# A change to a kernel

A Trainium2 kernel in Tile. Each change is traced through the code before it is run; then its result is given, and at the end why.

## The inputs

From the reference program:

~~~python
D_MODEL = 1024
BATCH = 1
SEQ = 1024
DEPTH = 1
HEAD_DIM = 64
ROPE_THETA = 10000.0
EPS = 1e-6
ATTN_SCALE = HEAD_DIM ** -0.5
Q_BLOCK = 128
DSA_HEADS = 8
DSA_Q_RANK = 256
DSA_KV_RANK = 128
IDX_HEADS = 8
IDX_DIM = 64
IDX_SCALE = IDX_HEADS ** -0.5 * IDX_DIM ** -0.5
DSA_TOPK_MAX = 256
NSA_HEADS = 8
NSA_KV_HEADS = 2
NSA_GROUP = NSA_HEADS // NSA_KV_HEADS
CMP_BLOCK = 32
CMP_STRIDE = 16
SLC_BLOCK = 64
SLC_COUNT = 16
WINDOW = 512
FORCE_BONUS = 1e4
MIX_WIDTH = DSA_HEADS * HEAD_DIM + NSA_HEADS * HEAD_DIM
IN_SIZES = (DSA_Q_RANK, DSA_KV_RANK, IDX_DIM, IDX_HEADS,
            NSA_HEADS * HEAD_DIM, 3 * 2 * NSA_KV_HEADS * HEAD_DIM, NSA_HEADS * 3)
IN_WIDTH = sum(IN_SIZES)
MEM_LEN = 256
XATTN_HEADS = 4
XATTN_HEAD_DIM = 128
D_FF = 4 * D_MODEL
kernel_name = "hybrid_dsa_nsa_memory_block"
~~~

The reference program's inputs, by name, type and shape:

~~~text
x: float32 [1, 1024, 1024]
mem: float32 [1, 256, 1024]
norm1_g: float32 [1, 1024]
w_in: float32 [1, 1024, 1760]
dsa_cq_g: float32 [1, 256]
dsa_ckv_g: float32 [1, 128]
w_dsa_uq: float32 [1, 256, 512]
w_dsa_ukv: float32 [1, 128, 128]
w_idx_q: float32 [1, 256, 512]
idx_k_ln_g: float32 [1, 64]
idx_k_ln_b: float32 [1, 64]
dsa_qn_g: float32 [1, 64]
dsa_kn_g: float32 [1, 64]
nsa_cmp_pe: float32 [1, 2, 32, 64]
w_nsa_cmp: float32 [1, 2, 32, 64, 64]
nsa_qn_g: float32 [1, 64]
nsa_kn_g: float32 [1, 3, 64]
w_out: float32 [1, 1024, 1024]
norm2_g: float32 [1, 1024]
mem_norm_g: float32 [1, 1024]
w_xq: float32 [1, 1024, 512]
w_xk: float32 [1, 1024, 512]
w_xv: float32 [1, 1024, 512]
xq_norm_g: float32 [1, 128]
xk_norm_g: float32 [1, 128]
w_xo: float32 [1, 512, 1024]
norm3_g: float32 [1, 1024]
w_ff_in: float32 [1, 1024, 4096]
w_ff_out: float32 [1, 4096, 1024]
~~~

## The kernel

This version passes the check below. Parts that the changes do not touch are left out, as marked.

~~~python
import math
from contextlib import ExitStack, contextmanager
import numpy as np
import concourse.bass as bass
import concourse.tile as tile
from concourse import mybir
F32 = mybir.dt.float32
F32R = mybir.dt.float32r
BF16 = mybir.dt.bfloat16
U32 = mybir.dt.uint32
I32 = mybir.dt.int32
I16 = mybir.dt.int16
U16 = mybir.dt.uint16
AF = mybir.ActivationFunctionType
ALU = mybir.AluOpType
AX = mybir.AxisListType
BF = mybir.dt.np(BF16)
PSUM = bass.MemoryType.PSUM
DRAM = bass.MemoryType.DRAM
P = 128
L = 1024
DM = 1024
NT = L // P
PARTS = ((0, 4), (4, 4))
EPS = 1e-6
BIG = 1e30
TOPK = 256
IDX_SCALE = 8 ** -0.5 * 64 ** -0.5
XSCALE = 128 ** -0.5
NCMP = 63
KG = 2
NS = 4
G = 3
RINGS = {
    "p1": {"x4": 4, "st": 2, "relu": 4, "wraw": 4, "whi": 6, "wlo": 6, "c8": 4, "c4": 2, "kraw": 5},
    "p2": {"x4": 3, "relu": 3, "wlo": 4, "c8": 3, "c4": 1, "kraw": 4},
    "dn": {"b4": 4, "h": 12, "relu": 4, "wraw": 2, "whi": 4, "wlo": 4},
    "res": {"b4": 4, "g": 2},
    "d2": {"b4": 4, "xo": 2, "h": 8, "relu": 4, "wraw": 6, "whi": 8, "wlo": 8},
    "d4": {"w": 2, "hh": 10, "hl": 10},
    "d3": {"h": 12, "relu": 2, "wraw": 3, "whi": 9, "wlo": 9},
}
PSUMS = {"p1": {"D": 4, "M": 3, "C": 1}, "main": {"S": 2, "PT": 2, "PV": 1, "D": 2, "M": 1}}
TAGS = {"p1": ("D", "M", "C"), "p2": ("D", "M", "D"), "dn": ("D", "M"), "d2": ("S", "PT"), "d3": ("D", "M")}
PLAN_HEAD = ("ag", "av")
PLAN_MAIN = ("ag",)
PLAN_TAIL = ("av",)
SLC, WIN, DSA, IDX = 0, 2, 4, 5
CF = 64
CMP_WITH = (WIN, SLC)
_INS = ["x", "mem", "w_dsa_ukv", "w_ff_out", "norm2_g", "mem_norm_g", "xk_norm_g", "norm3_g"]
def shape_constants():
    half = 32
    inv = (10000.0 ** (-(np.arange(half, dtype=np.float32) / np.float32(half)).astype(np.float64))).astype(np.float32)
    ang = (np.arange(L, dtype=np.float32)[:, None] * inv[None, :]).astype(np.float64)
    cos, sin = np.cos(ang).astype(np.float32), np.sin(ang).astype(np.float32)
    c2 = np.concatenate([cos, cos], 1)
    s2 = np.concatenate([-sin, sin], 1)
    end = np.minimum(np.arange(64) * 16 + 31, L - 1)
    i = np.arange(P)
    masks = np.zeros((P, 640), np.float32)
    masks[:, :128] = np.where(i[None, :] > i[:, None], 0.0, BIG)
    masks[:, 512:] = np.where(i[None, :] <= i[:, None], 0.0, BIG)
    tt = np.arange(L).reshape(NT, P)
    n = np.arange(64)
    cm = np.where((n[None, None, :] * 16 + 31 <= tt[:, :, None]) & (n < NCMP), 0.0, BIG).astype(np.float32)
    return {
        "c_ident": np.eye(P, dtype=np.float32),
        "c_trig": np.ascontiguousarray(np.concatenate([cos, s2], 1).reshape(NT, P, 96).transpose(1, 0, 2)),
        "c_ctab": np.tile(np.stack([c2[end], s2[end]], 1), (2, 1, 1)),
        "c_masks": masks.astype(BF),
        "c_cmask": np.ascontiguousarray(cm.transpose(1, 0, 2)).astype(BF),
    }
W_IN_CHUNKS = {4: [(968, 256)], 0: [(0, 256)], 1: [(256, 200), (1736, 24)], 5: [(1224, 256)], 6: [(1480, 256)],
               2: [(456, 256)], 3: [(712, 256)]}
TILED = ("w_out", "w_xq", "w_xk", "w_xv", "w_xo", "w_dsa_uq", "w_idx_q", "w_ff_in")
ROWS = ("dsa_cq_g", "dsa_ckv_g", "nsa_kn_g1", "nsa_kn_g1", "nsa_kn_g2", "nsa_kn_g2", "dsa_kn_g", "idx_k_ln_g", "idx_k_ln_b",
        "dsa_qn_g", "nsa_qn_g", "nsa_kn_g0", "xq_norm_g")
# ... lines 79 to 94 left out
TC_ARGS = {"schedule_with_timeline_sim": True}
PACES = (1.5, 1.35, 1.35, 1.75, 1.75)
REST = 70.0
def drain(gen):
    for _ in gen:
        pass
# ... lines 101 to 114 left out
def until_first(ga, ta, gb, tb):
    da = db = 0.0
    while True:
        if da * tb <= db * ta:
            w = next(ga, None)
            if w is None:
                return
            da += w
        else:
            db += next(gb, None) or tb
        yield
# ... lines 126 to 130 left out
        held = part > len(projected)
# ... lines 132 to 151 left out
def chain(*gens):
    for x in gens:
        yield from x
def alternate(*streams):
    streams = list(streams)
    i = 0
    while streams:
        i %= len(streams)
        w = next(streams[i], None)
        if w is None:
            streams.pop(i)
        else:
            i += 1
            yield w
def take(gen, amount):
    done = 0.0
    while done < amount:
        w = next(gen, None)
        if w is None:
            return
        done += w
        yield w
def build(nc, tc, I, C, out):
    v, s, g, te = nc.vector, nc.scalar, nc.gpsimd, nc.tensor
    ctx = ExitStack()
    W = {n: I[n][0] for n in I}
    cst = ctx.enter_context(tc.tile_pool(name="cst", bufs=1))
    dr = ctx.enter_context(tc.tile_pool(name="dr", bufs=1, space=DRAM))
    psum = {"pool": None, "n": None}
    at_pool = tc.tile_pool(name="at", bufs=1, side="right", reuse_waits="tile")
    at = at_pool.__enter__()
    sp_pool = tc.tile_pool(name="sp", bufs=1, side="right", reuse_waits="tile")
    srow = sp_pool.__enter__()
    pre_pool = tc.tile_pool(name="pre", bufs=1, reuse_waits="tile")
    pre = pre_pool.__enter__()
    p1_pool, p1_psum = tc.tile_pool(name="p1", bufs=1, reuse_waits="tile"), tc.tile_pool(name="ps1", bufs=1, space=PSUM)
    p1 = p1_pool.__enter__()
    psum.update(pool=p1_psum.__enter__(), n=PSUMS["p1"])
    def pst(tag, shape):
        return psum["pool"].tile(shape, F32, tag=tag, name="ps" + tag, bufs=psum["n"][tag],
                                 padded_shape=[P, 512 // int(np.prod(shape[2:]))] + list(shape[2:]))
    def ring(pool, tag, shape, dt=F32):
        n = RINGS[pool.name if isinstance(pool.name, str) else "dn"][tag]
        return pool.tile(shape, dt, tag=tag, name=tag, bufs=n)
    def row(ap):
        return ap[None, :]
    def const(name, shape, pool=cst):
        t = pool.tile(shape, F32, tag=name, name=name)
        nc.sync.dma_start(t, C[name])
        return t
    def const16(name, shape):
        t = at.tile(shape, BF16, tag=name, name=name)
        nc.sync.dma_start(t, C[name])
        return t
    def rows_of(dst, o):
        nc.sync.dma_start(dst, C["rows"][:, o:o + dst.shape[-1]].to_broadcast(list(dst.shape)))
    def swap(x):
        return halves(x)[..., ::-1, :]
    def halves(x):
        if len(x.shape) == 2:
            return x.rearrange("p (j i) -> p j i", j=2)
        return x.rearrange("p h (j i) -> p h j i", j=2)
    def mm(o, a, b, start, stop):
        te.matmul(o, a, b, start=start, stop=stop)
    def small(pool, tag, w, dt=F32, bufs=2, p=P):
        return pool.tile([p, w], dt, tag=tag, name=tag, bufs=bufs)
    late = {}
    gains = {"norm1_g": at.tile([P, DM // P], F32, tag="g1", name="g1")}
    nc.scalar.dma_start(gains["norm1_g"], C["norm1_gT"])
    ident = cst.tile([P, P], F32, tag="c_ident", name="c_ident")
    r1 = at.tile([P, NT], F32, tag="r1", name="r1")
    consts = cst.tile([P, 2], F32, tag="consts", name="consts")
    mhalf, ones = consts[:, 0:1], consts[:, 1:2]
    v.memset(mhalf, -0.5)
    v.memset(ones, 1.0)
    def rsqrt_of(pool, ss, n, w, tag):
        ms = small(pool, tag + "ms", w)
        v.tensor_scalar(ms, ss, 1.0 / n, EPS, op0=ALU.mult, op1=ALU.add)
        r = small(pool, tag + "r", w)
        g.tensor_tensor(r, ms, mhalf[:, 0:1].to_broadcast([P, w]), op=ALU.pow)
        return r
    def split_ps(src, hi, lo, by=None):
        if by is None:
            late["round"] = s.activation(hi, src, AF.Copy).ins
            late["split"] = v.tensor_tensor(lo, src, hi, op=ALU.subtract).ins
        else:
            s.activation(hi, src, AF.Identity, scale=by)
            v.scalar_tensor_tensor(lo, src, by, hi, op0=ALU.mult, op1=ALU.subtract)
    def factor(pool, x_t, junk, r):
        s.activation(junk, x_t, AF.Square)
        part_ = small(pool, "nrd", P)
        v.tensor_reduce(part_, junk.rearrange("p k c -> p c k"), axis=AX.X, op=ALU.add)
        ss = pst("M", [P, 1])
        mm(ss, part_, ones, True, True)
        ms = small(pool, "nms", 1)
        v.tensor_scalar(ms, ss, 1.0 / DM, EPS, op0=ALU.mult, op1=ALU.add)
        g.tensor_tensor(r, ms, mhalf, op=ALU.pow)
    def split_x(x_t, xs):
        s.activation(xs[0], x_t, AF.Copy)
        v.tensor_tensor(xs[1], x_t, xs[0], op=ALU.subtract)
    plan = {"i": 0, "w": PLAN_MAIN}
    def split_w(raw, hi, lo, by=None, gain=None):
        h, l = by or plan["w"][plan["i"] % len(plan["w"])]
        plan["i"] += 0 if by else 1
        if gain is not None:
            for k in range(raw.shape[1]):
                s.activation(hi[:, k, :], raw[:, k, :], AF.Identity, scale=gain[:, k:k + 1])
            for k in range(raw.shape[1]):
                v.scalar_tensor_tensor(lo[:, k, :], raw[:, k, :], gain[:, k:k + 1], hi[:, k, :],
                                       op0=ALU.mult, op1=ALU.subtract)
            return
        if h == "a":
            s.activation(hi, raw, AF.Copy)
        elif h == "v":
            v.tensor_copy(hi, raw)
        else:
            g.tensor_scalar(hi, raw, 1.0, 1.0, op0=ALU.mult, op1=ALU.mult)
        (v if l == "v" else g).tensor_tensor(lo, raw, hi, op=ALU.subtract)
    def load_w(pool, shape, *srcs, gain=None):
        raw = ring(pool, "wraw", shape)
        for dst, src in srcs:
            nc.sync.dma_start(dst(raw), src)
        hi, lo = ring(pool, "whi", shape, F32R), ring(pool, "wlo", shape, F32R)
        split_w(raw, hi, lo, None, gain)
        return hi, lo
    made, behind = {}, []
    def keep_behind(n):
        while len(behind) > n:
            for dst, src in behind.pop(0):
                nc.sync.dma_start(dst, src.bitcast(F32))
    def keep_split(key, ws):
        kept = [dr.tile(list(w.shape), F32, tag=f"W{a}{key[0]}_{key[1]}", name=f"W{a}{key[0]}_{key[1]}") for a, w in enumerate(ws)]
        made[key] = kept
        behind.append(list(zip(kept, ws)))
        keep_behind(4)
    ORDER = {4: (0, 1), 0: (2, 0), 1: (1, 2), 5: (0, 1), 6: (2, 0), 2: (1, 2), 3: (1, 2)}
    def load_split(pool, chunk, h):
        where = ORDER[chunk][h]
        got = []
        for k in (2 * h, 2 * h + 1):
            srcs = made[chunk, k]
            if where == 0:
                both = pre.tile([P, 2, KG, 256], F32R, tag="w", name="w", bufs=2)
                ws = [both[:, a] for a in range(2)]
            elif where == 1:
                ws = [pre.tile(list(src.shape), F32R, tag="w1", name="w1", bufs=4) for src in srcs]
# ... lines 298 to 304 left out
    def load_whole(pool, shape, *srcs):
        wholes["i"] += 1
        if pool.name == "p2" and wholes["i"] % 2 == 0:
            raw = pre.tile(shape, F32, tag="w1", name="w1", bufs=4)
        else:
            raw = ring(pool, ("whi", "wlo")[wholes["i"] % 2], shape)
        for dst, src in srcs:
            nc.sync.dma_start(dst(raw), src)
        return [raw]
    turns = {"i": 0}
    banks = {}
    def bank(pool, shape):
        turns["i"] += 1
        tags = banks[pool.name]
        return pst(tags[turns["i"] % len(tags)], shape)
    def to_T(pool, x_t, xs, nk, tags=None):
        for c in range(0, nk, 4):
            m = min(4, nk - c)
            turns["i"] += 1
            tag = tags[turns["i"] % len(tags)] if tags else TAGS[pool.name][1]
            pt = pst(tag, [P, m, P])
            for j in range(m):
                te.transpose(pt[:, j, :], x_t[:, (c + j) * P:(c + j + 1) * P], ident)
            if len(xs) == 2:
                split_ps(pt, xs[0][:, c:c + m, :], xs[1][:, c:c + m, :])
            elif c % 8 == 0:
                s.activation(xs[0][:, c:c + m, :], pt, AF.Copy)
            else:
                v.tensor_copy(xs[0][:, c:c + m, :], pt)
    def norm_T2(pool, x_t, gb, xs, tags=None):
        ss = small(pool, "nss", 1)
        s.activation(xs[0], x_t.rearrange("p (k c) -> p k c", c=P), AF.Square, accum_out=ss)
        r = rsqrt_of(pool, ss, DM, 1, "n")
        for c in range(0, DM, 512):
            xn = ring(pool, "relu", [P, 512])
            v.scalar_tensor_tensor(xn, x_t[:, c:c + 512], r[:, 0:1], gb[c // 512], op0=ALU.mult, op1=ALU.mult)
            to_T(pool, xn, [x[:, c // P:c // P + 4] for x in xs], 4, tags)
    def tile_of(wsrc, k0, kn, parts, chunk=None):
        if chunk is not None:
            return C[f"{wsrc}{chunk}"][k0 // KG]
        (c0, n), = parts
        if isinstance(wsrc, str):
            return C[wsrc][c0 // n, k0 // KG]
        return wsrc[k0 * P:(k0 + kn) * P, c0:c0 + n].rearrange("(k p) n -> p k n", p=P)
    LAST_FIRST = (4, 5, 6, 7, 0, 1, 2, 3)
    def weights(pool, xs, nk, wsrc, parts, chunk=None, ks=None, gain=None):
        w = sum(n for _, n in parts)
        if chunk is not None and (chunk, 0) in made:
            for h in range(nk // KG // 2):
                yield from load_split(pool, chunk, h)
            return
        for k0 in (ks or range(nk))[::KG]:
            kn = min(KG, nk - k0)
            srcs = [(lambda r: r, tile_of(wsrc, k0, kn, parts, chunk))]
            by = None if gain is None else gain[:, k0:k0 + kn]
# ... lines 360 to 362 left out
            for k in range(kn):
                yield [x[:, k, :] for x in ws]
    def gemm(pool, xs, nk, nt, wsrc, chunks, consume, begun=None, keep=None, ks=None, gain=None):
        for ci, parts in enumerate(chunks):
            w = sum(n for _, n in parts)
            gr = begun[ci] if begun and ci < len(begun) else list(
                weights(pool, xs, nk, wsrc, parts, None if keep is None else keep + ci, ks, gain))
            for t in range(nt):
                pt = pst(TAGS[pool.name][0], [P, w])
                for i, k in enumerate(ks or range(nk)):
                    if len(xs) == 1:
                        mm(pt, xs[0](t, k), gr[i][0], i == 0, i == nk - 1)
                        continue
                    wh, wl = gr[i]
                    xh, xl = xs[0](t, k), xs[1](t, k)
                    mm(pt, xh, wh, i == 0, False)
                    mm(pt, xh, wl, False, False)
                    mm(pt, xl, wh, False, i == nk - 1)
                consume(ci, t, pt)
                yield nk * (5 - len(xs)) * w / 2400.0
    def row_by_row(pool, xs, nk, nt, wsrc, chunks, consume):
        gs = [list(weights(pool, xs, nk, wsrc, parts)) for parts in chunks]
        for t in range(nt):
            for ci, (parts, gr) in enumerate(zip(chunks, gs)):
                yield from gemm(pool, [lambda _, k, x=x, t=t: x(t, k) for x in xs], nk, 1, wsrc, [parts],
                                lambda c, u, pt, ci=ci, t=t: consume(ci, t, pt), [gr])
    def xT(pool, nt, whole=False):
        parts = [pool.tile([P, DM // P, nt * P], F32 if whole else F32R, tag="x" + n, name="x" + n)
                 for n in ("h" if whole else "hl")]
        return (parts, [lambda t, k, x=x: x[:, k, t * P:(t + 1) * P] for x in parts],
                lambda t: [x[:, :, t * P:(t + 1) * P] for x in parts])
    def gain(pool, src, tag="x4"):
        gb = ring(pool, tag, [P, DM])
        nc.sync.dma_start(gb, row(src).to_broadcast([P, DM]))
        return gb
    def gain2(pool, src):
        gs = [ring(pool, "h", [P, 512]) for _ in range(2)]
        for i, gb in enumerate(gs):
            nc.sync.dma_start(gb, row(src[i * 512:(i + 1) * 512]).to_broadcast([P, 512]))
        return gs
    qraw = [[[dr.tile([P, n, 256], F32, tag=f"q{k}{t}{c}", name=f"q{k}{t}{c}") for c in range(2)] for t, n in PARTS]
            for k in range(3)]
    oT_dr = [[dr.tile([P, 4, P], F32, tag=f"o{t}{c}", name=f"o{t}{c}") for c in range(2)] for t in range(NT)]
    KX = [[dr.tile([P, 2, 256], F32R, tag=f"KX{a}{c}", name=f"KX{a}{c}") for c in range(2)] for a in range(2)]
    VX = [[dr.tile([P, 2, 256], F32R, tag=f"VX{a}{c}", name=f"VX{a}{c}") for c in range(2)] for a in range(2)]
    x2_dr = [dr.tile([P, DM], F32, tag=f"x2{t}", name=f"x2{t}") for t in range(NT)]
    ahead = {}
    def load_x(t):
        ahead[t] = small(srow, "S", L, bufs=NS).rearrange("p (k c) -> p k c", c=P)
        return nc.sync.dma_start(ahead[t], C[f"x_T{t}"])
    def norm_ahead(pool):
# ... lines 414 to 430 left out
    def constants():
        sm = pre.tile([P, 960], F32, tag="sm", name="sm")
        ctab = sm[:, 832:960].rearrange("p (a d) -> p a d", d=64)
        rows_of(sm[:, 0:832], 0)
        nc.sync.dma_start(ctab, C["c_ctab"])
        v.tensor_tensor(ctab[:, 0, :], ctab[:, 0, :], qg[:, 2, :], op=ALU.mult)
        v.tensor_tensor(ctab[:, 1, :], ctab[:, 1, :], qgs[:, 2, :], op=ALU.mult)
        return sm
    def project(pool, part, late, st):
# ... lines 440 to 443 left out
        if not whole:
            def w_in_of(chunk):
                return weights(pool, xf, DM // P, "w_in", W_IN_CHUNKS[chunk], chunk, None, gains["norm1_g"])
# ... lines 447 to 451 left out
            for t in range(1, nt):
                load_x(t)
            nc.sync.dma_start(ident, C["c_ident"])
            late["next"] = list(w_in_of(0))
            yield 1.0
# ... lines 457 to 467 left out
        KT = []
# ... lines 469 to 473 left out
        def stage_q(k, c, t, pt):
            if t == 0:
                qst[:] = [ring(pool, "x4" if whole else "c8" if k == 0 else "st", [P, nt, 256])]
            if k != 1 and t % 2 == part:
                late["evicted"] = v.tensor_copy(qst[0][:, t, :], pt).ins
            elif k == 1:
                s.activation(qst[0][:, t, :], pt, AF.Identity, scale=r1[:, t0 + t:t0 + t + 1])
            else:
                s.activation(qst[0][:, t, :], pt, AF.Copy)
            if t == nt - 1:
                nc.sync.dma_start(qraw[k][part][c], qst[0])
        def consume(ci, t, pt):
            T = t0 + t
# ... lines 487 to 510 left out
            if ci == 4:
# ... lines 512 to 515 left out
                for a in range(4):
                    te.transpose(p2[:, a, :], kd[:, a, :, :].rearrange("p b d -> p (b d)"), ident)
                for kv in range(2):
                    src = p2[:, kv * 2:kv * 2 + 2, :]
                    s.activation(KT[kv][0:64, :, t * P:(t + 1) * P], src[0:64], AF.Copy)
                    v.tensor_copy(KT[kv][64:128, :, t * P:(t + 1) * P - 1], src[64:128, :, 1:])
            if ci in (5, 6):
                b = ci - 5
                V = st["V"][b]
# ... lines 525 to 527 left out
        def w_in(chunks, first, begun=None):
            return gemm(pool, xf, DM // P, nt, "w_in", chunks,
                        lambda ci, t, pt: consume(ci + first, t, pt), begun and [begun], first, None, gains["norm1_g"])
        def consume_kv(ci, t, pt):
            s.activation(kraw[t][:, DSA, :], pt[:, :64], AF.Copy)
            split_ps(pt[:, 64:128], st["Vd"][:, t0 + t, 0, :], st["Vd"][:, t0 + t, 1, :])
        def k_prep():
            for t in range(nt):
                T = t0 + t
# ... lines 537 to 552 left out
                for h0, hn in ((0, 4), (4, 2)):
                    p2 = pst("M", [P, hn, P])
                    for h in range(hn):
                        te.transpose(p2[:, h, :], kd[:, h0 + h, :, :].rearrange("p b d -> p (b d)"), ident)
                    dst = st["K"][:, h0:h0 + hn, CF + T * P:CF + (T + 1) * P]
                    s.activation(dst, p2, AF.Copy)
                    v.tensor_tensor(dst[64:128], p2[64:128], dst[64:128], op=ALU.subtract)
                for u in range(4 if part + t == 0 else 0):
# ... lines 561 to 573 left out
        if whole:
            wkv = [[pool.tile([P, P], F32, tag="wkv", name="wkv")]]
# ... lines 576 to 584 left out
        if not whole:
            late["q"] = pre.tile([P, 4, 64], F32, tag="q", name="q")
            nc.sync.dma_start(late["q"], qraw[1][0][0][:, 0, :].rearrange("p (h d) -> p h d", d=64))
            keep_behind(0)
        def up(k, name):
            xs = [lambda t, k, c=c: c[:, t, k, :] for c in cq]
            chunks = [[(0, 256)], [(256, 256)]]
            begun = [list(weights(pool, xs, 2, name, parts)) for parts in chunks] if whole else None
            return gemm(pool, xs, 2, nt, name, chunks, lambda ci, t, pt: stage_q(k, ci, t, pt), begun)
# ... lines 594 to 598 left out
    def compress(pool, part, KT, pe, st, ctab):
        t0, nt = PARTS[part]
        m0, nm = t0 * 8, nt * 8
        for kv in range(2):
# ... lines 603 to 610 left out
            if part == 0:
                b1 = small(pool, "cb1", 1, p=64)
                s.activation(b1, cp[64:128, 1, nm:n], AF.Copy)
                v.tensor_tensor(cb, cp[0:64, 0, nm:n], b1, op=ALU.add)
            cT = st["cT"][kv]
            s.activation(cT[:, :, m0:m0 + nm], cp[0:64, :, 0:nm], AF.Identity, bias=cb[:, 0:1])
            c1 = ring(pool, "relu", [P, 2, nm])[0:64]
            s.activation(c1, cp[64:128, :, 0:nm], AF.Copy)
            skip = 1 if part == 0 else 0
            dst = cT[:, :, m0 + skip - 1:m0 + nm - 1]
            v.tensor_tensor(dst, dst, c1[:, :, skip:], op=ALU.add)
            p2 = pst("M", [P, P])
            if kv == 0:
                te.transpose(p2[:, 0:64], cT.rearrange("p a n -> p (a n)"), ident[0:64, 0:64])
                ta = ring(pool, "relu", [P, 6, 64])
                ss = small(pool, "kcss", 1)
                s.activation(ta[:, 0, :], p2[:, 0:64], AF.Copy)
                s.activation(ta[:, 1, :], p2[:, 0:64], AF.Square, accum_out=ss)
                r = rsqrt_of(pool, ss, 64, 1, "kc")
# ... lines 630 to 634 left out
                p3 = pst("M", [P, 2, 64])
                te.transpose(p3.rearrange("p a n -> p (a n)"), kcd.rearrange("p a n -> p (a n)"), ident)
                h0 = CMP_WITH[part]
                Kc = st["K"][:, h0:h0 + 2, 0:CF]
                s.activation(Kc, p3, AF.Copy)
                v.tensor_tensor(Kc[64:128], p3[64:128], Kc[64:128], op=ALU.subtract)
            else:
                Vc = st["Vc"][part] = at.tile([P, 2, 2, 64], F32R, tag="Vc", name="Vc", bufs=len(PARTS))
                c2 = ring(pool, "relu", [P, 2, 2, 64])[0:64]
                v.tensor_copy(c2, cT[:, :, None, :].to_broadcast([64, 2, 2, 64]))
                for gg in range(2):
                    te.transpose(p2[:, gg * 64:(gg + 1) * 64], c2[:, gg, :, :].rearrange("p b n -> p (b n)"), ident[0:64, 0:64])
                split_ps(p2.rearrange("p (a d) -> p a d", a=2), Vc[:, :, 0, :], Vc[:, :, 1, :])
            yield 1.0
    def part_of(t):
        return max(i for i, (a, _) in enumerate(PARTS) if a <= t)
    def q_rows(aw, t, kind, hg):
        part = part_of(t)
        if aw is None:
            q = late["q"]
            room = small(srow, "S", L, bufs=NS)
            ta, tb = [room[:, c:c + 256].rearrange("p (h d) -> p h d", d=64) for c in (0, 256)]
            qd = room[:, 512:].rearrange("p (h b d) -> p h b d", h=4, b=2)
            tab = pre.tile([P, 2, 64], F32, tag="qt", name="qt")
# ... lines 659 to 665 left out
        if kind == 2:
            A, B = cos[:, t, None, None, :].to_broadcast([P, 4, 2, 32]), sin[:, t, :]
        else:
            g.tensor_tensor(halves(tab[:, 0, :]), halves(qg[:, kind, :]), cos[:, t, None, :].to_broadcast([P, 2, 32]), op=ALU.mult)
            g.tensor_tensor(tab[:, 1, :], sin[:, t, :], qgs[:, kind, :], op=ALU.mult)
            A, B = halves(tab[:, 0, :])[:, None, :, :].to_broadcast([P, 4, 2, 32]), tab[:, 1, :]
# ... lines 672 to 682 left out
    def q_prep(aw, t, kind, hg):
        qd = late.pop("qd") if "qd" in late else q_rows(aw, t, kind, hg)
        own = ("iqh", "iql", 1) if kind == 2 else ("qh", "ql", 2)
        qh = aw.tile([P, 4, P], F32R, tag=own[0], name=own[0], bufs=own[2])
        ql = aw.tile([P, 4, P], F32R, tag=own[1], name=own[1], bufs=own[2])
        p2 = pst("PT", [P, 4, P])
        for h in range(4):
            te.transpose(p2[:, h, :], qd[:, h, :, :].rearrange("p b d -> p (b d)"), ident)
        split_ps(p2, qh, ql)
        return qh, ql
    def chunks_of(n, ahead=False):
        if n <= (3 if ahead else 4):
            return [(0, n)]
        if ahead and n == 8:
            return [(0, 2), (2, 3), (5, 3)]
        a = n // 2 if ahead else (n + 1) // 2
        return [(0, a), (a, n - a)]
# ... lines 700 to 742 left out
                s.activation(step, over, AF.Sign, bias=nd)
                s.activation(c, step, AF.Identity, scale=-0.5 * (1 << b), bias=c)
                yield 0.1
        last = small(aw, "tkm", 1)
        v.tensor_scalar(last, th[:, 1:2], -1.0, None, op0=ALU.mult)
        v.tensor_scalar(mask, hi, low, None, op0=ALU.is_gt)
        v.scalar_tensor_tensor(mask, lo, last, mask, op0=ALU.is_gt, op1=ALU.add, accum_out=cnt)
        v.tensor_scalar(cnt, cnt, -1.0, float(TOPK), op0=ALU.mult, op1=ALU.add)
        eq = hi.bitcast(BF16)
        v.tensor_scalar(lo, lo, last, None, op0=ALU.is_equal)
        v.scalar_tensor_tensor(eq, hi, low, lo, op0=ALU.is_equal, op1=ALU.mult)
        v.tensor_tensor_scan(lo, eq, eq, 0.0, op0=ALU.add, op1=ALU.bypass)
        v.scalar_tensor_tensor(eq, lo, cnt[:, 0:1], eq, op0=ALU.is_le, op1=ALU.mult)
        v.tensor_tensor(mask, mask, eq, op=ALU.add)
        v.tensor_scalar(mask, mask, 1.0, -BIG, op0=ALU.subtract, op1=ALU.mult)
        st["dm"][t] = mask
        yield 0.1
    def scores(aw, qh, ql, K, kt0, nk, mask, gate, ahead=None):
        sums = small(aw, "sums", 2)
        Ss = []
        for hh in range(2):
            S = small(srow, "S", L, bufs=NS)[:, :nk * P]
            mn = small(aw, "mn", 3, bufs=4)
            for i, (c, n) in enumerate(chunks_of(nk, ahead is not None)):
                f = CF if ahead and i == 0 else 0
                sp = pst("S", [P, f + n * P])
                mv = K(kt0 + c, kt0 + c + n, f)
                mm(sp, qh[hh], mv, True, False)
                mm(sp, ql[hh], mv, False, True)
                if f:
                    ahead(hh, sp[:, 0:f])
                sp = sp[:, f:]
                dst = S[:, c * P:(c + n) * P]
                m = mask(c, n)
                low, so_far = mn[:, i:i + 1], mn[:, i - 1:i] if i else None
                if m is None:
                    v.tensor_scalar(dst, sp, 1.0, so_far, op0=ALU.mult, op1=ALU.min, accum_out=low)
                else:
                    v.tensor_tensor_reduce(out=dst, in0=sp, in1=m, scale=1.0, scalar=so_far if i else 3e38,
                                           op0=ALU.add, op1=ALU.min, accum_out=low)
            s.activation(S, S, AF.Exp, bias=low, scale=-1.0, accum_out=sums[:, hh:hh + 1])
            Ss.append(S)
        v.reciprocal(sums, sums)
        for hh in range(2):
            g.tensor_scalar(Ss[hh], Ss[hh], sums[:, hh:hh + 1], 1.0 if gate is None else gate[:, hh:hh + 1],
                            op0=ALU.mult, op1=ALU.mult)
        return Ss
    def values(aw, pv, Ss, V, kt0, nk, first, last):
        for c in range(0, nk, 2):
            n = min(2, nk - c)
            p2 = pst("PT", [P, n, 2, P])
            for j in range(n):
                for hh, S in enumerate(Ss):
                    te.transpose(p2[:, j, hh, :], S[:, (c + j) * P:(c + j + 1) * P], ident)
            ph = aw.tile([P, 2, 2, P], F32R, tag="ph", name="ph", bufs=2)[:, :n]
            pl = aw.tile([P, 2, 2, P], F32R, tag="pl", name="pl", bufs=2)[:, :n]
            split_ps(p2, ph, pl)
            for j in range(n):
                kt = c + j
                vv = V(kt0 + kt)
                mm(pv, vv, ph[:, j], first and kt == 0, False)
                mm(pv, vv, pl[:, j], False, last and kt == nk - 1)
    def finish(aw, t, c, pv):
        oc = small(aw, "oc", 256)[0:64].rearrange("p (h q) -> p h q", h=2)
        s.activation(oc, pv[64:128], AF.Copy)
        v.tensor_tensor(oc, pv[0:64], oc, op=ALU.add)
        nc.sync.dma_start(oT_dr[t][c // 4][:, c % 4, :].rearrange("(h d) q -> d h q", h=2), oc)
    def pair(qh, ql, p):
        i = 2 * p
        return [qh[:, i + a, :] for a in range(2)], [ql[:, i + a, :] for a in range(2)]
    def causal_mask(t):
        return lambda c, n: causal[:, 512 - n * P:] if c + n == t + 1 else None
    def gate_of(st, t, h0, n, br):
        return st["gi"][:, t, :].rearrange("p (h b) -> p h b", b=3)[:, h0:h0 + n, br]
    def nsa(aw, st, t):
        kt0 = max(0, t - 4)
        def win_mask(c, n):
            if kt0 + c + n == t + 1:
                return causal[:, 512 - n * P:]
            return window[:, :n * P] if c == 0 and t >= 4 else None
        def cmp_probs(hg, p):
            S = small(aw, "cS", P, bufs=1).rearrange("p (h n) -> p h n", h=2)
            S2 = small(aw, "cS2", 2 * P, bufs=1).rearrange("p (h b n) -> p h b n", h=2, b=2)
            mn, sums = small(aw, "cmn", 2), small(aw, "csum", 2)
            gate = gate_of(st, t, hg * 4 + 2 * p, 2, 0)
            def head(h, sp):
                v.tensor_tensor_reduce(out=S[:, h, :], in0=sp, in1=cmask[:, t, :], scale=1.0, scalar=1e29,
                                       op0=ALU.add, op1=ALU.min, accum_out=mn[:, h:h + 1])
                s.activation(S[:, h, :], S[:, h, :], AF.Exp, bias=mn[:, h:h + 1], scale=-1.0,
                             accum_out=sums[:, h:h + 1])
            def gated():
                v.tensor_scalar(sums, sums, 1e-30, None, op0=ALU.max)
                v.reciprocal(sums, sums)
                for h in range(2):
                    g.tensor_scalar(S2[:, h], S[:, h, None, :].to_broadcast([P, 2, 64]), sums[:, h:h + 1],
                                    gate[:, h:h + 1], op0=ALU.mult, op1=ALU.mult)
                return S2
            return head, gated
        def cmp_values(pv, hg, S):
            p2 = pst("PT", [P, 2, P])
            for h in range(2):
                te.transpose(p2[:, h, :], S[:, h].rearrange("p b n -> p (b n)"), ident)
            ph = aw.tile([P, 2, 2, P], F32R, tag="ph", name="cph", bufs=2)[:, 0]
            s.activation(ph, p2, AF.Copy)
            v.tensor_tensor(ph[64:128], p2[64:128], ph[64:128], op=ALU.subtract)
            mm(pv, st["Vc"][part_of(t)][:, hg, :, :].rearrange("p l d -> p (l d)"), ph, True, False)
        branches = {SLC: (0, causal_mask(t)), WIN: (kt0, win_mask)}
        with_cmp = CMP_WITH[part_of(t)]
        for hg in range(2):
            units = []
            for p in range(2):
                acc = []
                for h0 in sorted(branches, key=lambda x: x != with_cmp):
                    b, (kt, mk) = h0 // 2, branches[h0]
                    nk, first = t + 1 - kt, h0 == with_cmp
                    def sc(q, h0=h0, b=b, kt=kt, mk=mk, nk=nk, hg=hg, p=p, first=first):
                        head, gated = cmp_probs(hg, p) if first else (None, None)
                        Ss = scores(aw, *pair(*q, p), lambda c, e, f: st["K"][:, h0 + hg, CF - f + c * P:CF + e * P], kt, nk,
                                    mk, gate_of(st, t, hg * 4 + 2 * p, 2, b + 1), head)
                        return Ss, gated() if first else None
                    def va(Ss, b=b, kt=kt, nk=nk, hg=hg, p=p, acc=acc, first=first):
                        Ss, cS = Ss
                        if first:
                            acc.append(pst("PV", [P, 2, P]))
                            cmp_values(acc[0], hg, cS)
                        values(aw, acc[0], Ss, lambda k: st["V"][b][:, k, hg, :, :].rearrange("p l d -> p (l d)"),
                               kt, nk, False, not first)
                        if not first:
                            finish(aw, t, 4 + hg * 2 + p, acc[0])
                    units.append((0.25 * nk + 0.3 * first, sc, 0.45 * nk + 0.9 * first, va))
            yield (lambda hg=hg: q_prep(aw, t, 1, hg)), units
    def dsa(aw, st, t):
        for hg in range(2):
            units = []
            for p in range(2):
                def sc(q, p=p):
                    mk = causal_mask(t)
                    if t >= 2:
                        mk = lambda c, n: st["dm"][t][:, c * P:(c + n) * P]
                    return scores(aw, *pair(*q, p), lambda c, e, f: st["K"][:, DSA, CF + c * P:CF + e * P], 0, t + 1, mk, None)
                def va(Ss, hg=hg, p=p):
                    pv = pst("PV", [P, 2, P])
                    values(aw, pv, Ss, lambda k: st["Vd"][:, k, :, :].rearrange("p l d -> p (l d)"), 0, t + 1, True, True)
                    finish(aw, t, hg * 2 + p, pv)
                units.append((0.25 * (t + 1), sc, 0.45 * (t + 1), va))
            yield (lambda hg=hg: q_prep(aw, t, 0, hg)), units
    def attention(aw, st):
        groups = [(t, x) for t in range(NT) for x in chain(nsa(aw, st, t), dsa(aw, st, t))]
        q = groups[0][1][0]()
        late = None
        for i, (t, (_, units)) in enumerate(groups):
            nq = None
            for j, (ws, sc, wv, va) in enumerate(units):
                Ss = sc(q)
                done = t if late is None else late[3]
                yield done, ws
                if late is not None:
                    late[1](late[2])
                    yield done, late[0]
                late = (wv, va, Ss, t)
                if j == len(units) // 2 - 1 and i + 1 < len(groups):
                    nq = groups[i + 1][1][0]()
                    yield t, 0.7
            q = nq
        late[1](late[2])
        yield NT, late[0]
    def tile_work(t):
        return 4 * (1.2 + 0.7 * (t + 1) + 0.7 * min(t + 1, 5)) + 4 * 0.7 * (t + 1) + 2.8
    def attend(aw, st):
        main = attention(aw, st)
        held = []
        def of_tile(t):
            while True:
                x = held.pop() if held else next(main, None)
                if x is None:
                    return
                if x[0] > t:
                    held.append(x)
                    return
                yield x[1]
        for t in range(NT):
            if t + 1 in [a for a, _ in PARTS[1:]]:
                yield t, None
            n = {0: 2, 1: 3, 2: NT}.get(t, t + 1)
            side = index_mask(aw, st, n) if n < NT else iter(())
            for w in beside(of_tile(t), tile_work(t), side, 8 * 0.15 * (n + 1) + 3.4):
                yield t, w
        for x in main:
            yield x
    def memory(pool):
        rows = [[ring(pool, "relu", [P, 512]) for c in range(2)] for t in range(2)]
        xkg = ring(pool, "wraw", [P, P])
        mT = [ring(pool, "b4", [P, 4, 2 * P]) for _ in range(2)]
        xf = [lambda t, k: mT[k // 4][:, k % 4, t * P:(t + 1) * P]]
        def norms():
            both = pool.tile([P, 2, DM], F32, tag="xh", name="xh")
# ... lines 939 to 958 left out
        def consume_v(ci, t, pt):
            hl = ring(pool, "relu", [P, 2, 256], F32R)
            split_ps(pt, hl[:, 0, :], hl[:, 1, :])
            for a in range(2):
                g.dma_start(VX[a][ci][:, t, :], hl[:, a, :])
        def consume_k(ci, t, pt):
            raw = ring(pool, "relu", [P, 2, P])
            s.activation(raw, pt.rearrange("p (h d) -> p h d", d=P), AF.Copy)
            sq = ring(pool, "relu", [P, 2, P])
            s.activation(sq, raw, AF.Square)
# ... lines 969 to 979 left out
    def residual_add(x2):
        def add_to(ci, t, pt):
            w = pt.shape[-1]
            dst = x2[t][:, ci * w:(ci + 1) * w]
            v.tensor_tensor(dst, pt, dst, op=ALU.add)
        return add_to
    def norm_of(*a):
        norm_T2(*a)
        yield 1.0
    def heads(pool, nt, xo_of, stepwise=False):
        kx, pts, items, prs = {}, {}, [], {}
        def consume_q(ci, t, pt):
            if t == 0:
                kx["k", ci] = stored(KX, ci)
            items.append(memory_item(ci, t, pt))
            next(items[-1])
            if not stepwise and (ci, t) == (1, nt - 1):
                drain(steps())
# ... lines 998 to 1012 left out
        def stored(src, ci):
            hl = [ring(pool, "h", [P, 2, 256], F32R) for _ in range(2)]
            for a in range(2):
                g.dma_start(hl[a], src[a][ci])
            return hl
# ... lines 1018 to 1050 left out
        def memory_values(ci, us):
# ... lines 1052 to 1054 left out
            for h in range(2):
                p2 = pst(TAGS[pool.name][1], [P, 2, n])
                for k in range(2):
                    for i, t in enumerate(us):
                        te.transpose(p2[:, k, i * P:(i + 1) * P], prs[ci, t][:, h, k * P:(k + 1) * P], ident)
                ph, pl = ring(pool, "h", [P, 2, n], F32R), ring(pool, "h", [P, 2, n], F32R)
                split_ps(p2, ph, pl)
                split.append((ph, pl))
            pv = pst(TAGS[pool.name][0], [P, 2, n])
            for h, (ph, pl) in enumerate(split):
# ... lines 1065 to 1072 left out
            else:
                s.activation(dst[0], pv, AF.Copy)
        return consume_q, steps()
    def between(pool, t0, nt, x2s, keep, res=None, room=None):
# ... lines 1077 to 1118 left out
            def add_to(ci, t, pt):
                cs = slice(ci * 256, (ci + 1) * 256)
                v.tensor_tensor(kept[t][:, cs], pt, x2[t][:, cs], op=ALU.add)
# ... lines 1122 to 1129 left out
    def four_tiles(pool, x2, made):
        four = [[(c * 256, 256)] for c in range(4)]
        room = pool.tile([P, 4, DM], F32, tag="xl", name="xl")
# ... lines 1133 to 1147 left out
        def add(t):
            return lambda ci, _, pt: residual_add(x2)(ci, t, pt)
        def rows_out(t, first=None):
            yield from gemm(pool, begin(t), 8, 1, "w_out", four, add(t), first, None, LAST_FIRST)
        def normed(t):
            return norm_of(pool, x2[t], gb2, xt_of(t))
        def memory_heads(t0):
            if t0 == 0:
                xo = room[:, 2].rearrange("p (k n) -> p k n", k=4)
                xo_of = lambda ci: xo[:, ci * 2:ci * 2 + 2, :]
            else:
                xs = [ring(pool, "h", [P, 2, 2 * P]) for _ in range(2)]
                xo_of = lambda ci: xs[ci]
            consume_q, made["steps", t0] = heads(pool, 2, lambda ci: [xo_of(ci)], True)
            yield from gemm(pool, [lambda t, k: xf[0](t0 + t, k)], 8, 2, "w_xq", [[(0, 256)], [(256, 256)]], consume_q)
            rows = [lambda t, k: xo_of(k // 2)[:, k % 2, t * P:(t + 1) * P]]
            made["xo", t0] = gemm(pool, rows, 4, 2, "w_xo", four, lambda ci, t, pt: residual_add(x2)(ci, t0 + t, pt))
# ... lines 1165 to 1184 left out
    def pre_norms(pool, made, x2s):
        made["x"] = xT(pool, 4)
        made["g"] = gain2(pool, W["norm3_g"])
        for t in range(2):
            yield from norm_of(pool, x2s[t], made["g"], made["x"][2](t))
    def mlp(pool, t0, nt, x2s, made):
# ... lines 1191 to 1193 left out
        def other_norms():
            for t in range(2, nt):
                norm_T2(pool, x2[t], made["g"], xt_of(t))
                yield 1.0
        def feature(pt, gr, f, cols):
            fs = slice(f * P, (f + 1) * P)
            for k in range(8):
                wh, wl = gr[k]
                mm(pt[:, cols], wh[:, fs], xh[:, k, cols], k == 0, False)
                mm(pt[:, cols], wl[:, fs], xh[:, k, cols], False, False)
                mm(pt[:, cols], wh[:, fs], xl[:, k, cols], False, k == 7)
        def first_half(pts, gr):
            for f in range(2):
                feature(pts[f], gr, f, slice(0, 2 * P))
                yield 1.3 * 2
        banks[pool.name] = ("D", "D", "M")
        for f4 in range(8):
            hs = []
            for f2 in range(2):
# ... lines 1213 to 1221 left out
                for f in range(2):
# ... lines 1223 to 1226 left out
                    s.activation(r, r, AF.Square)
                    hh, hl = ring(pool, "h", [P, nt * P], F32R), ring(pool, "h", [P, nt * P], F32R)
                    g.tensor_scalar(hh, r, 1.0, 1.0, op0=ALU.mult, op1=ALU.mult)
                    g.tensor_tensor(hl, r, hh, op=ALU.subtract)
                    hs.append((hh, hl))
                    yield 1.3 * (2 if pts else nt)
            for c in range(2):
                gr = []
                for k in range(4):
                    r0 = (f4 * 4 + k) * P
                    gr.append(load_w(pool, [P, 512], (lambda r: r, W["w_ff_out"][r0:r0 + P, c * 512:(c + 1) * 512])))
                for t in range(nt):
                    pt = bank(pool, [P, 512])
                    ts_ = slice(t * P, (t + 1) * P)
                    for f in range(4):
                        hh, hl = hs[f]
                        wh, wl = gr[f]
                        mm(pt, hh[:, ts_], wh, f == 0, False)
                        mm(pt, hh[:, ts_], wl, False, False)
                        mm(pt, hl[:, ts_], wh, False, f == 3)
                    add_to(c, t, pt)
# ... lines 1248 to 1251 left out
    def mlp_tail(pool, res, x2s, t0, gb3, before_rest, open_wide):
        x2 = {}
        (xh, xl), _, xt_of = xT(pool, 4)
        def start(t):
            if t0 + t in x2s:
                x2[t] = x2s[t0 + t]
            else:
                x2[t] = ring(res, "b4", [P, DM])
                nc.sync.dma_start(x2[t], x2_dr[t0 + t])
            norm_T2(pool, x2[t], gb3, xt_of(t), ("M", "PT") if t > 1 else None)
# ... lines 1262 to 1283 left out
        def down(pt, hs, ws, us):
            for f, ((hh, hl), (wh, wl)) in enumerate(zip(hs, ws)):
                mm(pt, hh[:, us], wh, f == 0, False)
                mm(pt, hh[:, us], wl, False, False)
                mm(pt, hl[:, us], wh, False, f == len(hs) - 1)
        def group(f4, ts, last):
            hs = []
            for pt in features(f4, ts):
# ... lines 1292 to 1294 left out
                s.activation(r, r, AF.Square)
                hh, hl = ring(pool, "h", [P, n], F32R), ring(pool, "h", [P, n], F32R)
                g.tensor_scalar(hh, r, 1.0, 1.0, op0=ALU.mult, op1=ALU.mult)
                g.tensor_tensor(hl, r, hh, op=ALU.subtract)
                hs.append((hh, hl))
                yield 1.3 * len(ts)
            for c in range(2):
                cs = slice(c * 512, (c + 1) * 512)
                ws = []
                for k in range(0, 4, 2):
# ... lines 1305 to 1307 left out
                    for i in range(2):
                        hi, lo = ring(pool, "whi", [P, 512], F32R), ring(pool, "wlo", [P, 512], F32R)
                        split_w(raw[:, i, :], hi, lo)
                        ws.append((hi, lo))
                for t in ts:
                    pt = bank(pool, [P, 512])
# ... lines 1314 to 1318 left out
        def seven(wide, f4, sums, fresh, behind_norms):
            raws = []
            for i in range(2):
                raw = ring(wide, "w", [P, 8, 512])
                for r, at_ in enumerate((slice(0, 8, 7), slice(1, 4, 2))):
                    r0 = (f4 * 4 + 2 * i + r) * P
                    nc.sync.dma_start(raw[:, at_, :], W["w_ff_out"][r0:r0 + P, :].rearrange("p (c n) -> p c n", c=2))
                raws.append(raw)
            T = {"B11": 0, "B21": 1, "T1": 2, "B22": 3, "T2": 4, "T3": 5, "T4": 6, "B12": 7}
            def operand(b):
                ws = []
                for raw in raws:
                    hi, lo = ring(pool, "whi", [P, 512], F32R), ring(pool, "wlo", [P, 512], F32R)
                    with behind_norms(fresh):
                        split_w(raw[:, T[b], :], hi, lo, "av")
                    ws.append((hi, lo))
                return ws
            hs, rs = [], []
            def split_h(x, names):
                n = len(names)
                hh, hl = [ring(wide, "h" + z, [P, 2, 256], F32R) for z in "hl"]
                g.tensor_scalar(hh[:, 0:n, :], x[:, 0:n, :], 1.0, 1.0, op0=ALU.mult, op1=ALU.mult)
                g.tensor_tensor(hl[:, 0:n, :], x[:, 0:n, :], hh[:, 0:n, :], op=ALU.subtract)
                hs[-1].update({nm: (hh[:, u, :], hl[:, u, :]) for u, nm in enumerate(names)})
            for pt in features(f4, (0, 1, 2, 3)):
                r = ring(pool, "relu", [P, 512])
                s.activation(r, pt, AF.Relu)
                a = ring(pool, "h", [P, 2, 256])
                s.activation(a, r.rearrange("p (a n) -> p a n", a=2), AF.Square)
                rs.append(a)
                if len(rs) == 1:
                    hs.append({})
                    split_h(a, ("A11",))
                else:
# ... lines 1353 to 1358 left out
                    v.tensor_tensor(c[:, 1, :], a12, b[:, 1, :], op=ALU.subtract)
                    split_h(b, ("S1", "S2"))
                    split_h(c, ("S3", "S4"))
                    rs = []
# ... lines 1363 to 1367 left out
            for a, b, to in (("A11", "B11", "P1"), ("A12", "B21", (0, 0)), ("S1", "T1", "P5"), ("S4", "B22", (0, 1)),
                             ("S3", "T3", "P7"), ("S2", "T2", "P6"), ("A22", "T4", (2, 0))):
                ws = operand(b)
                for j in range(2):
# ... lines 1372 to 1379 left out
        def combine(sums):
            def add(dst, src):
                v.tensor_tensor(dst, src, dst, op=ALU.add)
            for j in range(2):
                c11, c12, c21, c22 = [x2[t + j][:, c * 512:(c + 1) * 512] for t in (0, 2) for c in range(2)]
                p1_, p5, p6, p7 = [sums[x][j] for x in ("P1", "P5", "P6", "P7")]
                for dst, src in ((c11, p1_), (p6, p1_), (p5, p6), (c12, p5), (c21, p6), (c21, p7), (c22, p5), (c22, p7)):
                    add(dst, src)
                    yield 0.7
# ... lines 1389 to 1400 left out
        def behind_norms(fresh):
            with ExitStack() as both:
                for ins in normed if fresh else ():
                    both.enter_context(tc.issue_after(ins))
                yield
        sums = {x: [wide.tile([P, 512], F32, tag=f"{x}{j}", name=f"{x}{j}") for j in range(2)] for x in ("P1", "P5", "P6", "P7")}
# ... lines 1407 to 1413 left out
    st = {
        "K": at.tile([P, 6, CF + L], F32R, tag="K", name="K"),
        "V": [at.tile([P, NT, 2, 2, 64], F32R, tag=f"V{b}", name=f"V{b}") for b in range(2)],
        "Vd": at.tile([P, NT, 2, 64], F32R, tag="Vd", name="Vd"),
        "Vc": {},
        "cT": [at.tile([64, 2, 64], F32, tag=f"cT{kv}", name=f"cT{kv}") for kv in range(2)],
        "cb": [at.tile([64, 1], F32, tag=f"cb{kv}", name=f"cb{kv}") for kv in range(2)],
        "wi": at.tile([P, NT, 8], F32, tag="wi", name="wi"),
        "gi": at.tile([P, NT, 24], F32, tag="gi", name="gi"),
# ... lines 1423 to 1430 left out
    qg = at.tile([P, 3, 64], F32, tag="qg", name="qg")
    rows_of(qg.rearrange("p a d -> p (a d)"), 832)
    v.tensor_scalar(qg[:, 0:2, :], qg[:, 0:2, :], -1.0, None, op0=ALU.mult)
    qgs = at.tile([P, 3, 64], F32, tag="qgs", name="qgs")
    v.tensor_copy(halves(qgs), swap(qg))
    late["small"] = constants()
    late["pe"] = p1.tile([P, 2, 32], F32, tag="pe", name="pe")
    nc.sync.dma_start(late["pe"], C["pe_T"])
    for _ in range(PARTS[0][1]):
        next(head)
    trig = const("c_trig", [P, NT, 96], at)
    cos, sin = trig[:, :, 0:32], trig[:, :, 32:96]
    masks = const16("c_masks", [P, 640])
    window, causal = masks[:, 0:512], masks[:, 128:640]
    cmask = const16("c_cmask", [P, NT, 64])
    xqg = cst.tile([P, 128], F32, tag="xqg", name="xqg")
# ... lines 1447 to 1451 left out
    psum.update(pool=ctx.enter_context(tc.tile_pool(name="ps", bufs=1, reuse_waits="tile", space=PSUM)), n=PSUMS["main"])
    aw_pool = tc.tile_pool(name="aw", bufs=1, side="right", reuse_waits="tile")
    dn_pool = tc.tile_pool(name="dn", bufs=1, reuse_waits="tile")
    aw = aw_pool.__enter__()
    projected = []
    late["x2s"] = {}
    def fill():
        for part in range(1, len(PARTS)):
            with tc.tile_pool(name="p2", bufs=1, reuse_waits="tile") as p2:
                yield from project(p2, part, late, st)
            projected.append(part)
        pre_pool.__exit__(None, None, None)
        dn = dn_pool.__enter__()
# ... lines 1465 to 1470 left out
        rows = dn.tile([P, 2, 8 * 256], F32, tag="xh", name="xh")
        room = [rows[:, 0, :].rearrange("p (t k n) -> p t k n", t=2, k=8),
                dn.tile([P, 2, 8, 256], F32, tag="xl", name="xl"), rows[:, 1, :].rearrange("p (k n) -> p k n", k=8)]
# ... lines 1474 to 1479 left out
    res_pool = tc.tile_pool(name="res", bufs=1, side="right", reuse_waits="tile")
# ... lines 1481 to 1484 left out
    d2_pool = tc.tile_pool(name="d2", bufs=1, side="right", reuse_waits="tile")
# ... lines 1486 to 1492 left out
    d3_pool = tc.tile_pool(name="d3", bufs=1, reuse_waits="tile")
    d3 = d3_pool.__enter__()
    d4_pool = tc.tile_pool(name="d4", bufs=1, side="right", reuse_waits="tile")
    def open_wide():
        d2_pool.__exit__(None, None, None)
        return d4_pool.__enter__()
# ... lines 1499 to 1503 left out
def kernel(**inputs):
# ... lines 1505 to 1507 left out
    arrays, I, C = {}, {}, {}
    for name in _INS:
        a = np.ascontiguousarray(inputs[name])
        arrays[f"in_{name}_dram"] = a
        I[name] = nc.dram_tensor(f"in_{name}_dram", a.shape, mybir.dt.from_np(a.dtype), kind="ExternalInput").ap()
    for name, a in {**shape_constants(), **laid_out({n: np.asarray(v) for n, v in inputs.items()})}.items():
        a = np.ascontiguousarray(a)
        arrays[f"in_{name}_dram"] = a
        C[name] = nc.dram_tensor(f"in_{name}_dram", a.shape, mybir.dt.from_np(a.dtype), kind="ExternalInput").ap()
    out = nc.dram_tensor("out_0_dram", (1, L, DM), F32, kind="ExternalOutput").ap()
# ... lines 1518 to 1522 left out
~~~

## The check

Each version is built for the chip and then run in the instruction-level simulator with its race detector on. The run must end, and the outputs must be finite and agree with the reference within bounds. A version can fail by a data race, a semaphore race, a deadlock, NaN or inf, wrong values, a read of memory that it has not written, or a refusal by the build. The simulator fills memory that was never written with NaN and refuses most reads of bytes that still belong to an earlier tile. Tile gives a tile its slot at its first write; tiles of one tag take their slots in the order in which the code first writes them, while other ready work may be reordered; a deadlock over slots is found when the kernel is built. The race detector takes semaphore waits and drains, with what follows from them, as order. Queue order serves between TensorE's matmuls and transposes, except in the row-tile case below; on another engine it does not order a compute instruction's write after an earlier compute instruction's read, whatever the distance. It also counts as data races, when nothing orders them, two engines on one PSUM bank and 32-partition quadrant, reads included; two matmuls from different row tiles of one tiling mode into one bank and quadrant; and two Pool instructions in which different Q7 cores both read or both write the same 16 partitions, the cores being counted from each operand's start partition. A wait on an engine's compute instruction covers its earlier compute instructions. Most reads of SBUF or PSUM bytes last written under another tensor's name are refused, padding included.

## Change 1, to the kernel above

~~~diff
--- before.py
+++ after.py
@@ -29,7 +29,7 @@
 XSCALE = 128 ** -0.5
 NCMP = 63
 KG = 2
-NS = 4
+NS = 2
 G = 3
 RINGS = {
     "p1": {"x4": 4, "st": 2, "relu": 4, "wraw": 4, "whi": 6, "wlo": 6, "c8": 4, "c4": 2, "kraw": 5},
@@ -221,6 +221,7 @@
     ident = cst.tile([P, P], F32, tag="c_ident", name="c_ident")
     r1 = at.tile([P, NT], F32, tag="r1", name="r1")
     consts = cst.tile([P, 2], F32, tag="consts", name="consts")
+    identr = at.tile([P, P], F32R, tag="identr", name="identr")
     mhalf, ones = consts[:, 0:1], consts[:, 1:2]
     v.memset(mhalf, -0.5)
     v.memset(ones, 1.0)
@@ -786,14 +787,19 @@
         for hh in range(2):
             g.tensor_scalar(Ss[hh], Ss[hh], sums[:, hh:hh + 1], 1.0 if gate is None else gate[:, hh:hh + 1],
                             op0=ALU.mult, op1=ALU.mult)
-        return Ss
+        out_ = []
+        for S in Ss:
+            S2 = aw.tile([P, L], F32R, tag="S2", name="S2", bufs=1)[:, :nk * P]
+            nc.sync.dma_start(S2.bitcast(F32), S)
+            out_.append(S2)
+        return out_
     def values(aw, pv, Ss, V, kt0, nk, first, last):
         for c in range(0, nk, 2):
             n = min(2, nk - c)
             p2 = pst("PT", [P, n, 2, P])
             for j in range(n):
                 for hh, S in enumerate(Ss):
-                    te.transpose(p2[:, j, hh, :], S[:, (c + j) * P:(c + j + 1) * P], ident)
+                    te.transpose(p2[:, j, hh, :].bitcast(F32R), S[:, (c + j) * P:(c + j + 1) * P], identr)
             ph = aw.tile([P, 2, 2, P], F32R, tag="ph", name="ph", bufs=2)[:, :n]
             pl = aw.tile([P, 2, 2, P], F32R, tag="pl", name="pl", bufs=2)[:, :n]
             split_ps(p2, ph, pl)
@@ -887,6 +893,7 @@
                 units.append((0.25 * (t + 1), sc, 0.45 * (t + 1), va))
             yield (lambda hg=hg: q_prep(aw, t, 0, hg)), units
     def attention(aw, st):
+        s.activation(identr, ident, AF.Copy)
         groups = [(t, x) for t in range(NT) for x in chain(nsa(aw, st, t), dsa(aw, st, t))]
         q = groups[0][1][0]()
         late = None
~~~

### Trace

1. The diff, hunk by hunk.
   - `NS = 4` becomes `NS = 2`. This sets the ring of tag "S" in `srow`, used by `load_x`, `q_rows` and `scores`, with 4096 bytes per partition per slot.
   - `identr`, [128,128] F32R, one slot in pool `at`, 512 bytes per partition.
   - The end of `scores`: for each of the two heads, a tile "S2" of [P, L] F32R in pool `aw` with `bufs=1`, filled by a DMA on `nc.sync` from the head's S. The S2 tiles are returned in place of the S tiles.
   - `values`: the transpose reads S2 and `identr`, and writes the "PT" PSUM tile through a F32R view.
   - `attention`: one ScalarE copy writes `identr` from `ident`.

2. Space. "S" shrinks from 4 × 4096 = 16384 bytes to 8192. "S2" adds 4096 and `identr` adds 512. All of these sit on the right side, and the sum falls by 3584 bytes when `aw` is open. `srow` is opened before `aw`, so the peak with both open drops. Before `aw` opens, `at` is larger by 512 and `srow` smaller by 8192. Space gives no refusal.

3. `identr`: who writes it before the first read? `s.activation(identr, ident, AF.Copy)` is the first statement of the `attention` generator. The only readers are the transposes in `values`, reached later through `late[1](late[2])`. `ident` is loaded by `nc.sync.dma_start(ident, C["c_ident"])` in the first projection, and earlier transposes already use it. Tile tracks the write-then-read pair across ScalarE and TensorE. The values are 0 and 1, which a narrower float format holds exactly. This question ends with the write found under the right name.

4. Are the transpose operands legal? In, identity and output view are all F32R, each 4 bytes wide. The Trainium skill, on PSUM, says that transposes write the input dtype uncast, so an output view of the input's dtype fits. `p2` stays an F32 tile, [P, n, 2, P] with n at most 2, hence 2048 bytes, one bank. Each transpose writes 512 bytes. `split_ps(p2, ph, pl)` then reads the same tile as F32. Nothing printed makes this a refusal. Whether the builder objects to a F32R operand whose bytes a DMA wrote as F32 is not shown. The kernel already sends data by DMA into F32R tiles in `stored`, though those data were rounded earlier. Here the gated probabilities from GpSimd are unrounded F32. If a F32R transpose rounds them, `ph` + `pl` would lose low bits; the Trainium skill does not say by how much. That is a secondary numerical risk only.

5. Shapes of the DMA. `S` is `small(srow, "S", L, bufs=NS)[:, :nk * P]`, and `S2` is cut to the same `[:, :nk * P]`. The transposes read columns up to `(c + j + 1) * P`, at most nk·128. Every byte read from S2 has been written, so no unwritten tail is touched.

6. The S2 ring. Two tiles of one tag are made in one call: A for hh=0 and B for hh=1, with one slot. A gets the slot at its DMA. B's DMA is B's first write, so it needs A released. A's release depends on all of A's accessors. These are the DMA and every transpose of A in `values`, for every `c` and `j`. Could B's DMA precede those? No: with one slot it must follow the last of them. The remaining question is whether any transpose of A depends on B.

7. First trip, t=0, `nk = 1`. `values` has c=0, n=1: transpose A block 0, then transpose B block 0. A's sole reader comes before B's sole reader in the code. A is then free, B's DMA runs, and B's transpose runs. No cycle arises within this unit.

   The next unit's `sc` is traced before this unit's `va`. Its S2 tile C waits for B's release. The B transpose does not depend on C, so ready work can get around it if the scheduler picks it. Its third and fourth "S" tiles wait on the DMAs of A and B, and B's waits on A's transpose in the late `va`. That chain also ends in the older unit and closes no loop by data dependence alone.

8. Trip t=1, `nk = 2`. In code order the transposes are A0, B0, A1, B1, all into one PT tile. B0 waits for B's DMA, which waits for A1, and A1 stands after B0. If TensorE order is kept, the cycle closes here already. If the scheduler may bring A1 forward, this trip could survive. The claim of certainty should therefore not rest on this trip.

9. Middle trip, t=3, `nk = 4`. Chunks c=0 and c=2 use two PT tiles, and `PSUMS["main"]` gives `"PT": 2`. With free reordering A0, A1, A2, A3 could all be written ahead of any B transpose, provided that both PT slots are available. Survival is still conceivable.

10. Trip t=4, SLC branch: kt=0, `nk = t + 1 - kt` = 5. Chunks are c=0, 2, 4, so `values` writes three PT tiles, X, Y, Z.
    - A4, the last reader of A, writes Z, and Z's slot must come from X or Y, since "PT" has 2 slots.
    - Releasing X or Y requires `split_ps(p2, ph, pl)` on it, which reads the whole tile.
    - That read needs B's transposes, which fill `p2[:, j, 1, :]`.
    - B's transposes need B's DMA into S2.
    - B's DMA needs A's slot, hence A4.

    The loop is A4 → PT slot → split of X or Y → B0 or B2 → DMA of B → release of A → A4. No reordering breaks it, because tiles of one tag take their slots in code order and each edge is a true dependence or a slot. Taking B's turn before A is also excluded, as A is first written first.

11. Is this path reached? `groups` covers `t in range(NT)` with NT=8, and t=4 calls `nsa`, whose units all use `scores` and `values`. The window branch at t=4 has `kt0 = max(0, 0) = 0`, also nk=5. `dsa` at t=4 has nk=5. At the last trip, t=7, SLC has nk=8 and four PT tiles. The cycle is therefore met on every schedule, if not already at t=1.

12. `NS = 2` elsewhere. `load_x` makes an "S" tile per row tile, and the projection issues `load_x(t)` for t in 1..3 before yielding. The lines of the projection that consume them are left out, so whether four outstanding tiles on two slots stall is not decided. It could only bring another slot cycle forward. In `scores` itself, both heads' S tiles are live until the scaling: two tiles, two slots, which suffices for one call.

13. Hazards from the new DMA. GpSimd writes S, sync reads it, and the S slot is reused by a VectorE write; Tile sets the waits for each pair. The F32 and F32R views are of the same tile name. No race appears.

14. Weighing. The rounding in step 4 would show only in a finished run, and the operand-rule question there rests on no printed rule. The S2 ring with one slot, holding two tiles whose readers interleave, cannot be scheduled at t=4 and likely fails at t=1. Slot cycles are found at build time, before any simulation. The forecast is a deadlock reported when the kernel is scheduled.

Verdict before the run: it deadlocks (chance of passing: 2 in 100).

### Result

The version deadlocked.

~~~text
DeadlockException: Deadlock detected!
Tile S2_3367 (needed by I-3368, InstDMACopy from kernel.py::793) is waiting for a slot of tag 'S2' (without tag= or offset=, a tile's tag is its name) of pool 'aw' (bufs=1); all of that tag's slots are held by S2_3365.
Tile S_3423 (needed by I-3428, InstCustomDveAnt from kernel.py::782) is waiting for a slot of tag 'S' (without tag= or offset=, a tile's tag is its name) of pool 'sp' (bufs=2); all of that tag's slots are held by S_3353, S_3416.
Tile qta_4418 (needed by I-4424, InstActivation from kernel.py::673) is waiting for a slot of tag 'qta' (without tag= or offset=, a tile's tag is its name) of pool 'aw' (bufs=1); all of that tag's slots are held by qta_4041.
Tile psS_3603 (needed by I-3604, InstMatmult from kernel.py::215) is waiting for a slot of tag 'S' of pool 'ps' (bufs=2); all of that tag's slots are held by psS_3425, psS_3594.
Tile tkg_9150 (needed by I-9152, InstMemset from kernel.py::733) is waiting for a slot of tag 'tkg' (without tag= or offset=, a tile's tag is its name) of pool 'aw' (bufs=2); all of that tag's slots are held by tkg_4289, tkg_7098.
Tile tkt_9151 (needed by I-9153, InstMemset from kernel.py::734) is waiting for a slot of tag 'tkt' (without tag= or offset=, a tile's tag is its name) of pool 'aw' (bufs=2); all of that tag's slots are held by tkt_4290, tkt_7099.
Tile qd_4043 (needed by I-4056, InstTensorTensor from kernel.py::681) is waiting for a slot of tag 'qd' (without tag= or offset=, a tile's tag is its name) of pool 'aw' (bufs=1); all of that tag's slots are held by qd_3826.
Tile qin_4976 (needed by I-4977, InstDMACopy from kernel.py::662) is waiting for a slot of tag 'qin' (without tag= or offset=, a tile's tag is its name) of pool 'aw' (bufs=2); all of that tag's slots are held by qin_4416, qin_4645.
[cut]
~~~

## Trying a fix

Step 6 of the trace names the ring and step 10 its cycle: S2_3367, written by DMA I-3368, lacks the one slot that S2_3365 holds. The repair needs two slots, both heads being read together; narrowing "oc" pays for `identr`. The message is cut.

~~~diff
--- before.py
+++ after.py
@@ -790,5 +790,5 @@
         out_ = []
         for S in Ss:
-            S2 = aw.tile([P, L], F32R, tag="S2", name="S2", bufs=1)[:, :nk * P]
+            S2 = aw.tile([P, L], F32R, tag="S2", name="S2", bufs=2)[:, :nk * P]
             nc.sync.dma_start(S2.bitcast(F32), S)
             out_.append(S2)
@@ -810,5 +810,5 @@
                 mm(pv, vv, pl[:, j], False, last and kt == nk - 1)
     def finish(aw, t, c, pv):
-        oc = small(aw, "oc", 256)[0:64].rearrange("p (h q) -> p h q", h=2)
+        oc = small(aw, "oc", 256, bufs=1)[0:64].rearrange("p (h q) -> p h q", h=2)
         s.activation(oc, pv[64:128], AF.Copy)
         v.tensor_tensor(oc, pv[0:64], oc, op=ALU.add)
~~~

Both heads' copies now exist together, and the next unit's copies wait only for the older `va`. "S" and "S2" take 8192 bytes each, the original 16384; `identr` adds 512 and "oc" gives back 1024, so the attention peak does not grow. Hidden risks are the F32R transpose of unrounded data, refused or rounded, and the halved "S" ring. These leave the outcome near even. Chance of passing: 57 in 100.

The patched version passed the check.

The run confirms that two slots for "S2" end the deadlock and that the F32R path stays within bounds; the patched version was not run on a chip. It cures the fault and keeps the whole change. "narrowing "oc"" is wrong: its width stays and its slots fall from two to one. No run shows that hunk was needed. "wait only for the older `va`" holds for slots; the copies also need their own S.

## Why change 1 failed

The rule is that a tile takes its slot at its first write, as the check states, and keeps it until its last accessor is done. Before the change `values` read the "S" tiles themselves, and with `NS = 4` that ring held both heads' tiles of one `scores` call and of the next. The added loop put a one-slot ring between them, though `values` needs both heads together. The message does not give the row tile, so it does not pin which trip stopped. Its printed lines name no "PT" tile either: that link of step 10's cycle comes from the code.

On a chip. The build stops while the instructions are being ordered, so no program exists and nothing reaches a chip.

The trace in hindsight. Step 10 decided it, with step 6 naming the pair that the message prints first; recounting five blocks as three "PT" tiles on two slots holds.

Step 8 left open whether t=1 already fails; the message names no row tile. The patched version keeps `NS = 2`, so it settles step 12's doubt, which rested on left-out lines: the `load_x` tiles do not stall on two slots.

It also keeps the F32R transposes and the DMA through `S2.bitcast(F32)`, so step 4's doubts about a refusal and about lost low bits are settled for this check. With the second "S2" slot and the single "oc" slot, step 2's fall of 3584 bytes becomes a fall of 512, and that fits.

To carry over. When a change adds a staging tile inside a loop, count how many tiles of that tag the later reader needs alive together and compare with `bufs`; where the readers interleave, also follow the PSUM ring they write to see whether any reordering could free the first tile.
